# A change to a kernel

A Trainium2 kernel in raw Bass. Each change is traced through the code before it is run; then its result is given, and at the end why.

## The inputs

From the reference program:

~~~python
D_MODEL = 1024
BATCH = 1
SEQ = 512
DEPTH = 2
DEC_BATCH = 8
DEC_SEQ = 1
PAST_LEN = 4096
PAGE_SIZE = 128
N_A_LAYERS = DEPTH // 2
N_B_LAYERS = DEPTH - N_A_LAYERS
N_DENSE = (DEPTH + 1) // 2
N_MOE = DEPTH // 2
DN_HEADS = 6
DN_DK = 128
DN_DV = 128
DN_QK_DIM = DN_HEADS * DN_DK
DN_V_DIM = DN_HEADS * DN_DV
CONV_W = 4
CONV_DIM = 2 * DN_QK_DIM + DN_V_DIM
CHUNK = 64
MLA_HEADS = 6
Q_LORA = 384
KV_LORA = 256
QK_NOPE = 128
QK_ROPE = 64
V_HEAD = 128
ROPE_THETA = 10000.0
Q_BLOCK = 128
MLA_SCALE = (QK_NOPE + QK_ROPE) ** -0.5
N_MEM = 256
MEM_HEADS = 4
MEM_HD = 64
MEM_DIM = MEM_HEADS * MEM_HD
MIX_WIDTH = DN_V_DIM + MEM_DIM
IN_A = CONV_DIM + DN_V_DIM + 2 * DN_HEADS + MEM_DIM
IN_B = Q_LORA + MEM_DIM
D_FF = 2816
N_EXPERTS = 8
TOP_K = 2
D_FF_E = 1408
EPS = 1e-6
kernel_name = "yoco_gdn_mla_memory_decoder_step"
F32 = jnp.float32
~~~

The reference program's inputs, by name, type and shape:

~~~text
x_prompt: float32 [1, 512, 1024]
x_sample: float32 [8, 1, 1024]
cache_mem_k: float32 [2, 8, 256, 4, 64]
cache_mem_v: float32 [2, 8, 256, 4, 64]
cache_ckv: float32 [320, 128, 256]
cache_kpe: float32 [320, 128, 64]
state_delta: float32 [1, 8, 6, 128, 128]
state_conv: float32 [1, 8, 3, 2304]
page_table: int32 [8, 32]
mem_prompt: float32 [1, 256, 1024]
g_mix: float32 [2, 1024]
g_ffn: float32 [2, 1024]
g_final: float32 [1024]
w_in_a: float32 [1, 1024, 3340]
conv_w: float32 [1, 4, 2304]
a_log: float32 [1, 6]
dt_bias: float32 [1, 6]
g_onorm: float32 [1, 128]
w_in_b: float32 [1, 1024, 640]
g_qlora: float32 [1, 384]
w_q_b: float32 [1, 384, 1152]
g_kv: float32 [1024]
w_kv_a: float32 [1024, 320]
g_ckv: float32 [256]
w_uk: float32 [256, 6, 128]
w_uv: float32 [256, 6, 128]
g_mem: float32 [2, 1024]
w_mem_kv: float32 [2, 1024, 512]
w_out: float32 [2, 1024, 1024]
w_gate: float32 [1, 1024, 2816]
w_up: float32 [1, 1024, 2816]
w_down: float32 [1, 2816, 1024]
w_router: float32 [1, 1024, 8]
we_gate: float32 [1, 8, 1024, 1408]
we_up: float32 [1, 8, 1024, 1408]
we_down: float32 [1, 8, 1408, 1024]
~~~

## The kernel

This version passes the check below. Parts that the changes do not touch are left out, as marked.

~~~python
from contextlib import ExitStack
import concourse.bass as bass
from concourse import mybir
F32 = mybir.dt.float32
F32R = mybir.dt.float32r
U8 = mybir.dt.uint8
I32 = mybir.dt.int32
ALU = mybir.AluOpType
ACT = mybir.ActivationFunctionType
X = mybir.AxisListType.X
P = 128
D = 1024
KT = D // P
S = 512
NB = 8
T = S + NB
HALF = T // 2
HALVES = [(0, HALF), (HALF, T)]
NT = S // P
H = 6
HD = 128
CW = 4
QKV = 3 * H
CONV = QKV * HD
IN_A = CONV + H * HD + 2 * H + 256
MEM = 256
# ... lines 27 to 29 left out
KV = 256
ROPE = 64
QH = HD + ROPE
QHP = KV + ROPE
# ... lines 34 to 37 left out
PAGES = 32
GP = 8
NG = PAGES // GP
GROUPS = NB * NG
PSLOTS = 8
CHUNKS = GROUPS // 2
# ... lines 44 to 50 left out
GC = GP * QB
WS = 11
DS = 4
DENSE_WS = 8
GU_HIGH, D_HIGH = WS - DENSE_WS, 2
DENSE_USES = [len(range(s, 2 * FB, DENSE_WS)) for s in range(WS)]
# ... lines 57 to 65 stand in the diff
EX_LOADS = 2 * EX_PAIRS + 1
EX_AHEAD = 4
SS_AT = (NT + 1) * NE
# ... lines 69 to 77 left out
LENGTH_AT = [4, 6, 8, 10, 12, 14, 16] + [QKV + i for i in range(2 * H - 7)]
# ... lines 79 to 86 left out
YPARTS = [(0, 6 * P), (6 * P, D)]
# ... lines 88 to 90 left out
def build(nc, a, o):
    (y_prompt, y_sample, p_delta, p_conv, p_ckv, p_kpe, p_mem_k, p_mem_v, s_delta, s_conv, s_ckv, s_kpe) = o
    with ExitStack() as ctx:
# ... lines 94 to 100 left out
        def rounded(name, shape, over, at=0):
            return nc.alloc_sbuf_tensor_at(name, [P] + list(shape), F32R, offset=base[over] + at)[:]
# ... lines 103 to 106 left out
        hT = fixed("hT", [P, KT, T])
# ... lines 108 to 173 left out
        assert taken[0] <= shared, taken
# ... lines 175 to 181 left out
        assert taken[0] <= 600
        BGT = rstd[0:2 * H, :]
        arena_bytes = 102960
        arena = fixed("arena", [P, arena_bytes // 4])
        def place(at, *shape):
            n = 1
            for s in shape:
                n *= s
            assert at % 4 == 0 and at + 4 * n <= arena_bytes, (at, shape)
            v = arena[:, at // 4:at // 4 + n]
            if len(shape) == 2:
                v = v.rearrange("p (a b) -> p a b", a=shape[0])
            if len(shape) == 3:
                v = v.rearrange("p (a b c) -> p a b c", a=shape[0], b=shape[1])
            return v, at + 4 * n
        xtok, q = place(0, 5, D)
        gtok, q = place(q, D)
        cvtok, q = place(q, CONV)
        mtok, q = place(q, 2, D)
# ... lines 201 to 207 stand in the diff
        gdn0 = q
        U, q = place(q, 2, UW + 1)
        Y, q = place(q, 2, CONVW)
# ... lines 211 to 218 left out
        cout, _ = place(q, 2, 512)
        EG, q = place(q, S)
        DT, q = place(q, S)
        t1, _ = place(q, S)
# ... lines 223 to 233 stand in the diff
        d_ring, q = place(D_RING, DS, FB * P)
        def placed(name, q, *shape):
            _, end = place(q, *shape)
            return rounded(name, shape, "arena", q), end
        actH, q = placed("actH", 0, FB, T)
        actL, q = placed("actL", q, FB, T)
        hH, q = placed("hH", q, KT, T)
        hL = rounded("hL", [KT, T], "hT")
        d_high, q = placed("d_high", q, D_HIGH, FB * P)
        sg, q = place(q, 2, T)
        down_sum, q = place(q, 2, HALF)
        assert q <= D_RING
        square0, _ = place(0, KT, T)
        stream0, _ = place(FB * T * 4, KT, T)
        square1, _ = place(2 * FB * T * 4, KT, T)
        gu_high = rounded("gu_high", [GU_HIGH, KT, P], "w_ring", DENSE_WS * KT * P * 4)
        w_low = rounded("w_low", [WS, KT, P], "w_ring")
        d_low = rounded("d_low", [DS, FB * P], "arena", D_RING)
        xtok2, q = place(0, 5, D)
        gfin, q = place(q, D)
        back, _ = place(q, 10, D)
        htok, _ = place(q, 5, D)
        eact, q = placed("eact", q, FB, 2, SLOTS)
        eh, q = placed("eh", q, KT, 2, SLOTS)
# ... lines 258 to 260 left out
        yrow, q = place(q, 2, D)
        hrow, q = place(q, 2, D)
# ... lines 263 to 266 left out
        gu_at = [("arena", q + i * pair) for i in range(EX_SLOTS - 1)] + [("memkT", 0)]
        gu_slots = [both(f"gu_pair{i}", [KT, 2 * P], over, at) for i, (over, at) in enumerate(gu_at)]
        down_slots = [both(f"down_pair{i}", [FB, 2 * P], "w_ring", i * FB * 2 * P * 4) for i in range(EX_DOWN)]
        assert q % 32 == 0 and q + (EX_SLOTS - 1) * pair <= arena_bytes and EX_DOWN * FB * 2 == WS * KT
        ex_high = [rounded(f"ex_high{i}", [FB * P], "xT", i * FB * P * 4) for i in range(EX_HIGH)]
# ... lines 272 to 275 left out
        assert EX_HIGH * FB * P + (EX_OUT + 3) * SLOTS <= 2 * KT * T and base["hT"] == base["xT"] + KT * T * 4
        mq1, q = place(0, 2, T)
        after_mq1 = q
# ... lines 279 to 283 left out
        assert q - after_mq1 >= 4 * (TSLOTS - 1) * GP * QHP
# ... lines 285 to 288 left out
        mla0 = q
# ... lines 290 to 293 left out
        sq1, q = place(q, 3, T)
        rot, q = place(q, T)
# ... lines 296 to 302 stand in the diff
        Pa, q = place(q, NT, S)
        PTa, q = place(q, NT, S)
        page_slots, after_pages = place(mla0, PSLOTS - NG, GP * QHP)
        q = after_pages
        turned_last, after_pages = place(q, GP * QHP)
# ... lines 308 to 315 stand in the diff
        ring_slots = w_ring.rearrange("p s k c -> p (s k c)")[:, 0:NG * GP * QHP].rearrange("p (s c) -> p s c", s=NG)
        EARLY = NG // 2
        keys1 = w_ring.rearrange("p s k c -> p (s k c)")[:, EARLY * GP * QHP:EARLY * GP * QHP + NB * 2 * MEM].rearrange("p (n t c) -> p n t c", n=NB, t=2)
        assert EARLY * GP * QHP + NB * 2 * MEM <= NG * GP * QHP
        Wq = w_ring.rearrange("p s k c -> p (s k c)")[:, NG * GP * QHP:NG * GP * QHP + 2 * (CB + RB) * QB].rearrange("p (s c) -> p s c", s=2)
        assert NG * GP * QHP + 2 * (CB + RB) * QB <= WS * KT * P
# ... lines 322 to 325 left out
        def mem_space(at):
            Pm, q = place(at, 2, NT, MEM)
            PTm, q = place(q, 2, 2, S)
            prod, q = place(q, 2, MEM)
            Vb, q = place(q, NB, 2, MEM)
# ... lines 331 to 334 left out
        probs = [[qkv[:, 14 + 2 * i + t // 2, t % 2 * MEM:(t % 2 + 1) * MEM] for t in range(NT)] for i in range(2)]
        Pm1, PTm1, prod1, Vb1 = mem_space(mla0)
# ... lines 337 to 342 left out
        w_loaded = [sem(f"w_loaded{i}") for i in range(WS)]
        w_used = [sem(f"w_used{i}") for i in range(WS)]
# ... lines 345 to 361 left out
        h_ready = sem("h_ready")
# ... lines 363 to 377 left out
        samp_ready = sem("samp_ready")
# ... lines 379 to 423 left out
        h_high = sem("h_high")
        h_split = sem("h_split")
# ... lines 426 to 442 left out
        groups_used = sem("groups_used")
# ... lines 444 to 465 left out
        w_turn = [0]
        w_order = []
        loops = {}
        split_at = []
        loops["split_skip"] = 0
        top_user = {}
# ... lines 472 to 487 left out
        def filled(eng, key):
            b, _, s, v = result[key]
            eng.wait_ge(s, v)
            return bank[b]
        def bank_of(key):
            return bank[result[key][0]]
        def freed(eng, key):
            b, n, _, _ = result[key]
            eng.wait_ge(bank_free[b], n + 1)
        def weights_block(pe, key, rhs, spans, before=None):
            s = w_turn[0] % WS
            w_turn[0] += 1
            n = w_uses[s]
            w_uses[s] += 1
            w_order.append((key, s, n))
            pe.wait_ge(w_loaded[s], 16 * (n + 1))
            out = [claim(pe, (key, i), (w_used[s], n + 1)) for i in range(len(spans))]
            for kt in range(KT):
                if before is not None:
                    before(kt)
                for i, (lo, hi) in enumerate(spans):
                    mm = pe.matmul(out[i][:, 0:hi - lo], w_ring[:, s, kt, :], rhs[:, kt, lo:hi],
                                   start=(kt == 0), stop=(kt == KT - 1))
            mm.then_inc(w_used[s], 1)
        def split_parts(n):
            s, _, t, _ = split_at[n]
# ... lines 514 to 519 left out
        def block_used(eng, e, m, back=0):
            f0, w0, d0 = loops["dense"]
            if m < 2 * FB:
                s = m % DENSE_WS
                eng.wait_ge(w_used[s], e * DENSE_USES[s] + w0[s] + m // DENSE_WS + 1 - back * DENSE_USES[s])
# ... lines 525 to 545 left out
        def expert_loaded(eng, p, m):
            w0, d0, _ = loops["ex_loads"]
            if m < 2 * FB:
                j, _ = gu_load(m)
# ... lines 550 to 556 left out
        def expert_done(eng, p, m, back=0):
            eng.wait_ge(high_free, p * BLOCKS + (EX_HIGH + m + 1 - back * BLOCKS))
        block = ctx.enter_context(nc.Block())
        @block.tensor
        def _(pe):
# ... lines 562 to 569 left out
            def split_block(key, s, t, x_high, x_low, ready=None, late_ready=None):
                n, u = len(split_at), w_uses[s]
                w_uses[s] += 1
                w_order.append((key, s, u))
                split_at.append((s, u, t, top_user.get(t)))
                top_user[t] = s, u
                low, top = w_low[:, s], w_low[:, t]
                pe.wait_ge(split, n + 1 + loops["split_skip"])
                outs = [claim(pe, (key, i), (w_used[s], u + 1))[:, 0:HALF] for i in range(2)]
                for kt in range(KT):
                    if ready is not None:
                        ready(kt)
                    highs = [x_high[:, kt, lo:hi] for lo, hi in HALVES]
                    lows = [x_low[:, kt, lo:hi] for lo, hi in HALVES]
                    if late_ready is None:
                        mm = product(outs, low[:, kt, :], top[:, kt, :], lows, highs, kt == 0, kt == KT - 1)
                    else:
                        for out, x in zip(outs, highs):
                            pe.matmul(out, top[:, kt, :], x, start=(kt == 0), stop=False)
                        for out, x in zip(outs, highs):
                            pe.matmul(out, low[:, kt, :], x, start=False, stop=False)
                if late_ready is not None:
                    for kt in range(KT):
                        late_ready(kt)
                        for out, (lo, hi) in zip(outs, HALVES):
                            mm = pe.matmul(out, top[:, kt, :], x_low[:, kt, lo:hi], start=False, stop=(kt == KT - 1))
                mm.then_inc(w_used[s], 1)
# ... lines 597 to 663 left out
            for l in range(2):
                pe.wait_ge(mnT_ready, KT * (l + 1))
                for blk in range(4):
                    weights_block(pe, ("kv", l, blk), mnT[:, l], [(0, MEM)])
# ... lines 668 to 688 left out
                    mm = pe.matmul(b[0:n, t * n_cols:(t + 1) * n_cols], rstd[:, t * P:t * P + n], lane_of[:, 0:n_cols],
                                   start=True, stop=True)
                mm.then_inc(full(key), 1)
# ... lines 692 to 698 stand in the diff
                    i = LENGTH_AT.index(blk)
                    pe.wait_ge(l2_sq, i + 1)
                    for hf, (lo, hi) in enumerate(HALVES):
# ... lines 702 to 723 left out
            pe.wait_ge(cnew_ready, QKV)
            for g in range(5):
                n = min(4, QKV - 4 * g)
                b = claim(pe, ("cn", g))
                for j in range(n):
# ... lines 729 to 737 stand in the diff
            b = claim(pe, "skt")
            for h in range(H):
                mm = pe.matmul(b[rows_at(h), h // 4 * P:(h // 4 + 1) * P], qkv[:, H + h, T - QB:T], ident, start=True, stop=True)
# ... lines 741 to 744 left out
            def sample_reads(h):
                s = loops["state_slots"][h]
                b = claim(pe, "sk", pinned=7) if h == 0 else bank[7]
                pe.wait_ge(decayed, h + 1)
                for n in range(NB):
# ... lines 750 to 752 left out
                    if n == NB - 2:
                        mm.then_inc(w_used[s], 1)
# ... lines 755 to 886 left out
            def mem_out_rows(l, j):
# ... lines 888 to 895 left out
                mm.then_inc(full(("mo", l, j)), 1)
# ... lines 897 to 961 left out
            def dense_mixer(name, parts):
# ... lines 963 to 967 left out
                for e in range(parts):
                    for k in range(2 * FB):
                        s = k % DENSE_WS
                        _, low, top = block_parts(k)
                        pe.wait_ge(split, SPLIT_DENSE + e * BLOCKS + k + 1)
# ... lines 973 to 975 left out
                        for kt in range(KT):
                            if e == 0 and k == 0:
                                pe.wait_ge(h_split, PARTS_DENSE + kt + 1)
# ... lines 979 to 985 left out
                        mm.then_inc(w_used[s], 1)
                    pe.wait_ge(act_split, e * 2 * FB + 2 * FB + 1)
                    for i in range(KT):
                        _, low, top = block_parts(2 * FB + i)
                        pe.wait_ge(split, SPLIT_DENSE + e * BLOCKS + 2 * FB + i + 1)
# ... lines 991 to 1036 left out
            def mixed(kt):
                if kt < H:
                    pe.wait_ge(on_done, kt + 1)
                else:
                    freed(pe, ("mo", 0, 1))
                    pe.wait_ge(samp_ready, 1)
# ... lines 1043 to 1054 left out
            def kv_stream(kt):
                pe.wait_ge(h_ready, 2 * KT + kt + 1)
# ... lines 1057 to 1066 left out
            for blk in range(5):
                weights_block(pe, ("b", blk), stream1, HALVES, (lambda kt: pe.wait_ge(h_ready, 3 * KT + kt + 1)) if blk == 0 else None)
# ... lines 1069 to 1127 left out
            for h in range(H):
# ... lines 1129 to 1141 left out
                mm.then_inc(full(("ao", h)), 1)
# ... lines 1143 to 1196 left out
            for c in range(CHUNKS + 2):
# ... lines 1198 to 1204 left out
                for blk in range(CB + RB):
                    if c < CHUNKS:
# ... lines 1207 to 1211 left out
                    if 1 <= c <= CHUNKS and blk == 1:
                        largest_in_row(c - 1)
                    if 1 <= c <= CHUNKS and blk == 4:
# ... lines 1215 to 1217 left out
                if 1 <= c <= CHUNKS:
                    v = c - 1
                    pv = claim(pe, ("pv", v), (groups_used, 2 * v + 2), pinned=6 + v % 2)
                    for i in range(2 * GP):
                        values, _ = page_slot(2 * v + i // GP)
                        t, g = i % GP, i % 4
                        if t == 0:
                            pe.wait_ge(pexpT_ready, 2 * v + i // GP + 1)
                        mm = pe.matmul(pv[g * QB:(g + 1) * QB, 0:KV], pexpT[:, v % 2, i * QB:(i + 1) * QB],
                                       values[:, t * KV:(t + 1) * KV], start=(i < 4), stop=(i >= 2 * GP - 4))
                        if t == GP - 1:
                            mm.then_inc(groups_used, 1)
            lanes[0] = 8
            pe.wait_ge(olat_ready, NB)
            b = claim(pe, "ov")
            for h in range(H):
                for ct in range(2):
# ... lines 1235 to 1241 stand in the diff
            turn[0] = 0
            for hf in range(2):
                claim(pe, (("part", NORM_FFN1), hf), pinned=4 + hf)
# ... lines 1245 to 1247 left out
            def lane_parts(kt0):
                square_pair(NORM_FFN1, square2, kt0, 3 * KT + 5)
# ... lines 1250 to 1257 stand in the diff
            lanes[0] = 8
            turn[0] = 0
# ... lines 1260 to 1311 left out
            with pe.Fori(0, PASSES) as p:
                with pe.If(p < n_passes):
                    for m in range(2 * FB):
# ... lines 1315 to 1317 left out
                        _, low, top = expert_parts(m)
                        pe.wait_ge(split, p * BLOCKS + split0 + m + 1)
# ... lines 1320 to 1335 left out
                    for i in range(KT):
                        bk = 4 + i % 2
                        j, half = divmod(i, 2)
                        _, low, top = expert_parts(2 * FB + i)
                        pe.wait_ge(split, p * BLOCKS + split0 + 2 * FB + i + 1)
# ... lines 1341 to 1350 left out
        def _(dve):
# ... lines 1352 to 1356 left out
            def weights_low(n, skip=0):
                raw_block, low, top = split_parts(n)
                dve.wait_ge(high, skip + n + 1)
                dve.tensor_tensor(low, raw_block, top.bitcast(F32), ALU.subtract).then_inc(split, 1)
            def stream_low(low, src, top, nth):
                dve.wait_ge(h_high, nth + 1)
                dve.tensor_tensor(low, src, top.bitcast(F32), ALU.subtract).then_inc(h_split, 1)
            def norm(i, g, nth, new=True):
# ... lines 1365 to 1367 left out
                for kt in range(KT):
                    dve.scalar_tensor_tensor(out=hT[:, kt, :], in0=xT[:, kt, :], scalar=gains[:, kt, GAIN[g]:GAIN[g] + 1],
                                             in1=rstd, op0=ALU.mult, op1=ALU.mult).then_inc(h_ready, 1)
# ... lines 1371 to 1377 left out
            for l in range(2):
                for kt in range(KT):
                    b = filled(dve, ("memT", kt // 2))
                    dve.tensor_scalar(mnT[:, l, kt, :], b[:, (kt % 2) * MEM:(kt % 2 + 1) * MEM],
# ... lines 1382 to 1386 left out
            dve.tensor_copy(convw.rearrange("p a b -> p (a b)"), b[:, 0:QKV * 28]).then_inc(free("convw"), 1)
            for kt in range(KT):
                b = filled(dve, ("xT", kt))
                dve.tensor_copy(xT[:, kt, 0:S], b).then_inc(free(("xT", kt)), 1)
            b = filled(dve, "xTs")
# ... lines 1392 to 1398 stand in the diff
            link(dve.tensor_scalar(page_f, page_f, float(P // GP), run, ALU.mult, ALU.add))
            dve.tensor_copy(page_rows, page_f).then_inc(page_rows_ready, 1)
# ... lines 1401 to 1434 left out
            for blk in range(QKV):
# ... lines 1436 to 1441 left out
                for j in range(CW):
                    tap = convw[:, blk, 24 + j:25 + j]
                    if j == 0:
                        dve.tensor_scalar(y, u[:, 0:CONVW], tap, None, ALU.mult).then_inc(conv_y, 1)
                    else:
# ... lines 1447 to 1452 stand in the diff
                    gate_values()
                if blk == 4:
# ... lines 1455 to 1457 left out
                if blk - 2 in LENGTH_AT:
                    unit_length(LENGTH_AT.index(blk - 2))
# ... lines 1460 to 1465 stand in the diff
            dve.tensor_reduce(mask8, ident.rearrange("p (g k) -> p k g", k=QB)[:, QB - NB:QB, :], X, ALU.add)
            dve.tensor_tensor(qkp, qkv[:, 0:H, S:T], qkv[:, H:2 * H, S:T], ALU.mult).then_inc(qk_prod, 1)
# ... lines 1468 to 1480 left out
            for grp in range(2):
# ... lines 1482 to 1530 left out
                for c in range(NT):
                    cc = slice(c * P, (c + 1) * P)
                    for i, h in enumerate(heads):
                        b = filled(dve, ("o", h, c))
                        dve.tensor_copy(hT[:, h, cc], b[:, 0:P]).then_inc(free(("o", h, c)), 1)
# ... lines 1536 to 1547 left out
                if grp == 0:
# ... lines 1549 to 1554 left out
                    dve.tensor_tensor(hT[:, 0:H, S:T], sa, read[:, :, :, 0], ALU.add).then_inc(free("sk"), 1)
# ... lines 1556 to 1572 left out
            def mem_keys(l, n):
                _, _, Kb, prod, _ = mem_bufs[l]
# ... lines 1575 to 1591 left out
            def mem_sample_out(l):
# ... lines 1593 to 1601 left out
                dve.engine_nop().then_inc(samp_ready, 1)
# ... lines 1603 to 1622 left out
            def head_norm(h):
                for hf, (lo, hi) in enumerate(HALVES):
                    key = ("onr", h, hf)
                    b = filled(dve, key)
                    dve.tensor_tensor(hT[:, h, lo:hi], hT[:, h, lo:hi], b[:, 0:HALF], ALU.mult).then_inc(free(key), 1)
# ... lines 1628 to 1630 left out
            def to_stream(dst, kt, g):
                dve.tensor_scalar(dst[:, kt, :], xT[:, kt, :], gains[:, kt, GAIN[g]:GAIN[g] + 1], None, ALU.mult).then_inc(h_ready, 1)
            def low_stream(kt):
                dve.wait_ge(h_high, PARTS_DENSE + kt + 1)
                dve.tensor_tensor(hL[:, kt, :], stream0[:, kt, :], hH[:, kt, :].bitcast(F32), ALU.subtract).then_inc(h_split, 1)
# ... lines 1636 to 1639 left out
            def low_part(n):
                raw_block, low, top = block_parts(n % BLOCKS)
                dve.wait_ge(high, SPLIT_DENSE + n + 1)
# ... lines 1643 to 1819 left out
            def turn_rope(G):
# ... lines 1821 to 1823 left out
                _, kpe = page_slot(G)
                dve.transpose(turned[G % TSLOTS][:, GP * KV:GP * QHP], kpe)
            def turn_part(G, part):
                at = slice(part * GP * KV // 2, (part + 1) * GP * KV // 2)
                ckv, _ = page_slot(G)
# ... lines 1829 to 1835 left out
            for c in range(CHUNKS + 2):
# ... lines 1837 to 1867 left out
                if 1 <= c <= CHUNKS:
# ... lines 1869 to 1874 left out
                if 2 * c + 2 < GROUPS:
                    turn_part(2 * c + 2, 1)
                if 1 <= c <= CHUNKS:
# ... lines 1878 to 1881 left out
                if 2 * c + 3 < GROUPS:
# ... lines 1883 to 1885 left out
                if c >= 3 and c % 2:
# ... lines 1887 to 1896 left out
                    freed(dve, ("pvT", done))
                    for ct in range(2):
# ... lines 1899 to 1915 stand in the diff
                freed(dve, (("o", 1, blk), 1))
                to_stream(stream2, blk, NORM_FFN1)
            def over(v):
                return v.unsqueeze(2).to_broadcast([P, 5, NE])
            dve.memset(rtok, 1.0).then_inc(h_ready, 1)
# ... lines 1921 to 1923 left out
            dve.reciprocal(rtok, rtok).then_inc(h_ready, 1)
            dve.wait_ge(h_ready, 5 * KT + 2)
# ... lines 1926 to 1976 left out
            f0, _, _ = loops["experts"]
            split0 = SPLIT_EX
            per = EXPERT_USES
            for g in range(4):
                dve.wait_ge(h_high, PARTS_EX + g + 1)
# ... lines 1982 to 1993 left out
            with dve.Fori(0, PASSES) as p:
                with dve.If(p < n_passes):
                    def low_part(m):
                        raw_block, low, top = expert_parts(m)
                        dve.wait_ge(high, p * BLOCKS + split0 + m + 1)
# ... lines 1999 to 2017 left out
                    for g in range(4):
                        dve.wait_ge(h_high, p * 4 + PARTS_EX + 4 + g + 1)
# ... lines 2020 to 2048 left out
        def _(act):
# ... lines 2050 to 2057 left out
            def weights_high(n):
                s, u, _, before = split_at[n]
                raw_block, _, top = split_parts(n)
                act.wait_ge(w_loaded[s], 16 * (u + 1))
                if before is not None:
                    act.wait_ge(w_used[before[0]], before[1] + 1)
                act.activation(top, raw_block, ACT.Copy).then_inc(high, 1)
            def stream_high(top, src):
                act.activation(top, src, ACT.Copy).then_inc(h_high, 1)
            def squares(ready):
                for kt in range(KT):
                    ready(kt)
                    act.activation(hT[:, kt, :], xT[:, kt, :], ACT.Square).then_inc(sq_done, 1)
# ... lines 2071 to 2078 left out
            def stream_rms(i):
                parts(("part", i))
                rms(i, QB * D)
# ... lines 2082 to 2086 left out
            act.activation(memss, memss, ACT.Sqrt, bias=epst[:, 0:1], scale=1.0 / D).then_inc(mem_sq, 1)
            freed(act, "xTs")
            squares(lambda kt: None)
            for l in range(2):
# ... lines 2091 to 2094 left out
                for t in range(2):
                    b = filled(act, ("mtok", l, t))
                    act.activation(mkt[:, l, t, :], b[:, 0:MEM], ACT.Copy)
# ... lines 2098 to 2104 stand in the diff
                y = Y[:, blk % 2, :]
                act.activation(qkv[:, blk, 0:S], y[:, 0:S], ACT.Silu).then_inc(qkv_ready, 1)
                act.activation(qkv[:, blk, S:T], y[:, S + 3::CW], ACT.Silu).then_inc(qkv_ready, 1)
            def l2_root(blk):
# ... lines 2109 to 2111 left out
                for hf, (lo, hi) in enumerate(HALVES):
                    b = filled(act, ("l2", blk, hf))
                    act.activation(nr0[:, blk % 2, lo:hi], b[:, 0:HALF], ACT.Sqrt, bias=epst[:, 1:2] if q else epst[:, 0:1],
# ... lines 2115 to 2120 stand in the diff
                        act.wait_ge(conv_y, CW * (blk - 1))
                        act.wait_ge(cnew_ready, blk - 1)
                    copy(keys[0], u[:, 3:3 + HALF])
# ... lines 2124 to 2126 left out
                elif blk < QKV + H:
                    for hf, (lo, hi) in enumerate(HALVES):
                        copy(keys[hf], zs[:, blk - QKV, lo:hi], func=ACT.Silu)
                else:
                    for hf, (lo, hi) in enumerate(HALVES):
                        copy(keys[hf], mq0[:, blk - QKV - H, lo:hi])
# ... lines 2133 to 2139 left out
                if 1 <= blk <= QKV:
                    silu(blk - 1)
                if blk - 1 in LENGTH_AT:
                    l2_root(LENGTH_AT.index(blk - 1))
                if blk + 1 in LENGTH_AT:
                    i = LENGTH_AT.index(blk + 1)
# ... lines 2146 to 2164 left out
            act.wait_ge(conv_y, CW * QKV)
            act.wait_ge(cnew_ready, QKV)
            act.wait_ge(qkv_ready, 2 * QKV)
            def decay(h):
                s = loops["state_slots"][h]
                act.wait_ge(w_loaded[s], 16 * (loops["ring_before"][s] + 1))
# ... lines 2171 to 2174 left out
            def mask_keys(part):
                s = loops["mask_slots"][part]
                act.wait_ge(w_used[s], loops["ring_before"][s])
# ... lines 2178 to 2240 left out
            def mem_queries(l):
                b = filled(act, ("mqs", l))
                act.activation(mqst[0:NB, :], b[0:NB, 0:MEM], ACT.Copy).then_inc(free(("mqs", l)), 1)
# ... lines 2244 to 2263 left out
            def high_part(n):
                f0, w0, d0 = loops["dense"]
                e, m = divmod(n, BLOCKS)
                raw_block, _, top = block_parts(m)
                if m < 2 * FB:
                    s = m % DENSE_WS
                    act.wait_ge(w_loaded[s], e * 16 * DENSE_USES[s] + 16 * (w0[s] + m // DENSE_WS + 1))
# ... lines 2271 to 2275 left out
                if n < GU_HIGH:
                    s = DENSE_WS + (n + 1) % GU_HIGH
                    act.wait_ge(w_used[s], w0[s])
# ... lines 2279 to 2296 left out
            def square_of(dst, kt, nth):
                act.wait_ge(h_ready, nth + kt + 1)
                act.activation(dst[:, kt, :], xT[:, kt, :], ACT.Square).then_inc(sq_done, 1)
            freed(act, ("ds", H - 1, NT - 1))
            for h in range(H):
                act.activation(sqb[:, h, :], hT[:, h, :], ACT.Square).then_inc(on_sq, 1)
# ... lines 2303 to 2320 left out
            for kt in range(KT):
# ... lines 2322 to 2324 left out
                act.wait_ge(h_ready, KT + kt + 1)
                act.activation(hH[:, kt, :], stream0[:, kt, :], ACT.Copy).then_inc(h_high, 1)
# ... lines 2327 to 2348 left out
            for h in range(H):
# ... lines 2350 to 2359 left out
                copy(("ao", h), hT[:, h, 0:S])
# ... lines 2361 to 2364 left out
            for c in range(CHUNKS):
# ... lines 2366 to 2381 left out
                for half in range(2):
                    for a in range(QUAD):
                        src = pturn[half * QB:(half + 1) * QB, c % 2, :].rearrange("k (t a h) -> k t a h", t=GP, a=QUAD)[:, :, a, :]
# ... lines 2385 to 2408 stand in the diff
            for hf, (lo, hi) in enumerate(HALVES):
                copy((("part", NORM_FFN1), hf), rstd2[:, lo:hi])
            parts("rt_part")
            act.wait_ge(h_ready, 5 * KT + 1)
            b = filled(act, "rt")
            act.activation(rtok[:, 0:NT], b[:, SS_AT:SS_AT + 2 * NT:2], ACT.Sqrt, bias=epst[:, 0:1], scale=1.0 / (QB * D))
            act.activation(rtok[0:NB, NT:NT + 1], b[0:NB, SS_AT + 2 * NT:SS_AT + 2 * NT + 1], ACT.Sqrt, bias=epst[0:NB, 0:1],
                           scale=1.0 / (QB * D)).then_inc(sq_done, 1)
# ... lines 2417 to 2419 left out
            act.wait_ge(h_ready, 5 * KT + 2)
# ... lines 2421 to 2427 left out
            for g in range(4):
                b = filled(act, ("hx", g))
                act.activation(ehH[:, 2 * g:2 * g + 2, :], b[:, 0:2 * SLOTS].rearrange("p (a b) -> p a b", a=2), ACT.Copy).then_inc(h_high, 1)
# ... lines 2431 to 2439 left out
            with act.Fori(0, PASSES) as p:
                with act.If(p < n_passes):
                    def high_part(m):
                        raw_block, _, top = expert_parts(m)
                        expert_loaded(act, p, m)
                        act.wait_ge(high_free, p * BLOCKS + m + 1)
# ... lines 2446 to 2461 left out
                    for g in range(4):
                        act.wait_ge(hx, p * 4 + 4 + g + 1)
                        act.activation(ehH[:, 2 * g:2 * g + 2, :], bank[6 + g % 2][:, 0:2 * SLOTS].rearrange("p (a b) -> p a b", a=2),
                                       ACT.Copy).then_inc(h_high, 1)
# ... lines 2466 to 2482 left out
        def _(pool):
# ... lines 2484 to 2497 left out
            for l in range(2):
                for t in range(2):
                    freed(pool, ("mtok", l, t))
                    pool.dma_start(mem_out_k[l, t], mkt[:, l, t, :]).then_inc(mem_out, 16)
# ... lines 2502 to 2521 left out
            for g in range(5):
                n = min(4, QKV - 4 * g) * P
                cols = slice(g * 512, g * 512 + n)
                freed(pool, ("cn", g))
                pool.dma_start(p_conv[0, 0, :, cols], cout[0:3, g % 2, 0:n]).then_inc(co_out[g % 2], 16)
                pool.dma_start(s_conv[0, :, CW - 2, cols], cout[3:11, g % 2, 0:n]).then_inc(co_out[g % 2], 16)
# ... lines 2528 to 2584 left out
            def query_weights(n):
                if n >= 2:
                    pool.wait_ge(sc_done, NG * (n - 1))
# ... lines 2588 to 2592 left out
            for s in range(WS):
                if loops["projected"][s]:
                    pool.wait_ge(w_used[s], loops["projected"][s])
# ... lines 2596 to 2607 left out
            for G in range(PSLOTS, GROUPS):
                if G % NG == 0:
                    query_weights(G // NG)
                pool.wait_ge(groups_used, G - PSLOTS + 1)
# ... lines 2612 to 2634 left out
            with pool.Fori(0, PASSES) as p:
                with pool.If(p < n_passes):
                    pool.wait_ge(hx, p * 4 + 4)
                    pool.dma_start(hrow[0:ROWS], pass_rows(p + 1)).then_inc(hrow_in, 16)
                    pool.wait_ge(high_free, p * BLOCKS + EX_HIGH)
# ... lines 2640 to 2668 left out
        def _(sp):
            def load(dst, src, signal):
                sp.dma_start(dst, src).then_inc(signal, 16)
# ... lines 2672 to 2687 left out
            def weights(keys):
                for key in keys:
                    at, s, n = w_order.pop(0)
                    assert at == key
                    if n:
                        sp.wait_ge(w_used[s], n)
# ... lines 2694 to 2698 left out
                    elif kind == "a":
                        at = blk * P if blk < QKV + H else IN_A - MEM + (blk - QKV - H) * P
# ... lines 2701 to 2705 left out
                    elif kind == "ckv":
                        w = rows(a["w_kv_a"])[:, :, KV:KV + ROPE]
                        sp.dma_start(dst[:, :, 0:ROPE], w).then_inc(tables_in, 16)
                        sp.wait_ge(tables_in, 16)
# ... lines 2710 to 2716 left out
            sp.dma_start(g_on, a["g_onorm"].rearrange("l p -> p l"),
                         allow_slow_non_contiguous=True).then_inc(small_in, 16)
            sp.dma_start(g_ql, a["g_qlora"][0].rearrange("(k p) -> p k", p=P),
                         allow_slow_non_contiguous=True).then_inc(small_in, 16)
            sp.dma_start(g_ck, a["g_ckv"].rearrange("(k p) -> p k", p=P),
# ... lines 2722 to 2725 left out
            for j in range(GP):
                sp.dma_start(page_rows[j * P // GP:(j + 1) * P // GP, :],
                             a["page_table"].rearrange("n (g j) -> j (n g)", j=GP)[j].partition_broadcast(P // GP),
                             allow_slow_non_contiguous=True).then_inc(table_in, 16)
            weights([("a", i) for i in range(QKV + H + 2)])
# ... lines 2731 to 2737 stand in the diff
                ck = a["cache_mem_k"][l].rearrange("n (t p) h d -> n p t (h d)", p=P)
                for n in range(NB):
                    if n >= 2:
                        sp.wait_ge(kb_in[n % 2], 16 * (NB // 2 * l + n // 2))
# ... lines 2742 to 2747 left out
            def dense_mixer(name, parts, wg, wu, wd):
                f0, w0, d0 = loops[name]
                with sp.Fori(0, parts) as e:
                    for k in range(2 * FB):
                        s = k % DENSE_WS
                        sp.wait_ge(w_used[s], e * DENSE_USES[s] + w0[s] + k // DENSE_WS)
                        load(w_ring[:, s, :, :], (wu if k % 2 else wg)(e, k // 2), w_loaded[s])
                    for i in range(KT):
                        s, r = i % DS, i // DS
                        sp.wait_ge(d_used[s], e * 2 + d0[s] + r)
                        load(d_ring[:, s, :].rearrange("p (f c) -> p f c", f=FB), wd(e, i), d_loaded[s])
            freed(sp, ("ds", H - 1, NT - 1))
            sp.wait_ge(pd_out, 16 * H)
            memory_keys(0)
            memory_values(0)
            filled(sp, ("outer", H - 1, 1))
            weights([("o", 0, i) for i in range(3, 5)])
            sp.wait_ge(sd_out, 16 * H)
            weights([("o", 0, i) for i in range(5, KT)])
            filled(sp, ("mos", 0))
# ... lines 2768 to 2772 left out
            sp.wait_ge(d_used[DS - 1], loops["dense"][2][DS - 1] + 2 * DENSE_PARTS)
# ... lines 2774 to 2781 left out
            for s in range(WS):
                if loops["projected"][s]:
                    sp.wait_ge(w_used[s], loops["projected"][s])
# ... lines 2785 to 2788 left out
            for i in range(KT):
                k = ((i + 1) * KT * P - 1) // (GP * QHP)
                sp.wait_ge(groups_used, max(G for G in range(GROUPS) if G % PSLOTS == k) + 1)
                weights([("o", 1, i)])
            filled(sp, "ov")
            sp.wait_ge(rows_out, 16 * ZFILL)
            sp.wait_ge(ck_out, 16 * 10)
            load(gfin, a["g_final"].partition_broadcast(P), tables_in)
            w0, d0, _ = loops["ex_loads"]
            sp.wait_ge(spread, 160)
            for s in range(WS):
                sp.wait_ge(w_used[s], w0[s])
            sp.wait_ge(routed, 4)
            n_passes = sp.value_load(table[0:1, PASSES:PASSES + 1], min_val=1, max_val=PASSES)
            with sp.Fori(0, PASSES) as p:
                with sp.If(p < n_passes):
# ... lines 2805 to 2807 left out
                    for j in range(EX_LOADS):
                        s, r = j % EX_SLOTS, j // EX_SLOTS
                        sp.wait_ge(w_used[s], p * EX_USES[s] + w0[s] + r)
                        dst, _ = gu_slots[s]
# ... lines 2812 to 2817 left out
                    for s in range(EX_DOWN):
                        sp.wait_ge(d_used[s], p + d0[s])
                        load(down_slots[s][0], columns("we_down", s * 2 * P, (s + 1) * 2 * P), d_loaded[s])
            for t in range(NT + 1):
                sp.wait_ge(normed, t + 1)
# ... lines 2823 to 2826 left out
            sp.wait_ge(y_done, 16 * 5)
# ... lines 2828 to 2879 left out
~~~

## The check

Each version is built for the chip and then run in the instruction-level simulator with its race detector on. The run must end, and the outputs must be finite and agree with the reference within bounds. A version can fail by a data race, a semaphore race, a deadlock, NaN or inf, wrong values, a read of memory that it has not written, or a refusal by the build. The simulator fills memory that was never written with NaN and refuses most reads of bytes that still belong to an earlier tile.

## Change 1, to the kernel above

~~~diff
--- before.py
+++ after.py
@@ -57,9 +57,9 @@
 DENSE_USES[DENSE_WS:] = [0] * GU_HIGH
 BLOCKS = 2 * FB + KT
 SPLIT_AHEAD = 2
-SPLIT_DENSE, PARTS_DENSE = 0, 0
-SPLIT_O1, PARTS_O1 = 60, 8
-SPLIT_EX, PARTS_EX = 68, 17
+SPLIT_A, PARTS_A = 0, 0
+SPLIT_DENSE, PARTS_DENSE = 26, 8
+SPLIT_EX, PARTS_EX = 86, 16
 EXPERT_USES = [6, 5, 6, 5, 4, 4, 6, 6]
 EX_SLOTS, EX_DOWN, EX_HIGH, EX_OUT = 5, 4, 5, 4
 EX_PAIRS = FB // 2
@@ -201,7 +201,7 @@
         mnT, q = place(q, 2, KT, MEM)
         mscr, q = place(q, D)
         kvT, q = place(q, 2, 4, MEM)
-        mkt, q = place(q, 2, 2, MEM)
+        mkt, mkt_end = place(q, 2, 2, MEM)
         qkv, q = place(0, QKV, T)
         zs, q = place(q, H, T)
         mq0, q = place(q, 2, T)
@@ -223,11 +223,14 @@
         kbg, q = place(q, S)
         vn, q = place(q, 3, P)
         St, q = place(q, 3, P)
+        lmask_at = q
         lmw, q = place(q, 2 * LEVELS * P // 4)
         lmask = lmw.bitcast(U8).rearrange("p (l j) -> p l j", l=2 * LEVELS)
         sqb, q = place(gdn0, H, T)
         nrow, q = place(q, T)
         Vb0, _ = place(q, NB, 2, MEM)
+        assert mkt_end + KT * T * 4 <= lmask_at
+        hH0 = rounded("hH0", [KT, T], "arena", mkt_end)
         ktok = hT[:, KT - 1, 0:2 * P].rearrange("p (a c) -> p a c", a=2)
         vtok2 = Pm32.rearrange("p (a c) -> p a c", a=2)
         D_RING = arena_bytes // 32 * 32 - DS * FB * P * 4
@@ -296,7 +299,7 @@
         qlr, q = place(q, 3, T)
         rstd2, _ = place(q, T)
         stream1, _ = place(10400, KT, T)
-        square2, _ = place(mla0 + KT * T * 4, KT, T)
+        square2, _ = place(0, KT, T)
         stream2, _ = place(mla0, KT, T)
         knT, q = place(mla0, H, S)
         vtok, q = place(q, NT, H * P)
@@ -308,8 +311,6 @@
         turned3, _ = place(after_mq1, TSLOTS - 1, GP * QHP)
         turned = [turned3[:, k, :] for k in range(TSLOTS - 1)] + [turned_last]
         fourfold, _ = place(0, 4, 4 * QB)
-        oH1, q1 = placed("oH1", 5 * D * 4 - KT * T * 4, KT, T)
-        assert q1 <= after_mq1 + 2 * GP * QHP * 4
         wkT, q = place(q, H, 2 * P)
         wq8, q = place(after_pages, (CB + RB) * NB * H)
         zrow, q = place(q, ZCOLS)
@@ -692,7 +693,10 @@
             pe.wait_ge(lanes_ready, 2)
             lane_sums("ba_part", wba_lanes, hT, lambda kt: pe.wait_ge(h_ready, kt + 1))
             for blk in range(QKV + H + 2):
-                weights_block(pe, ("a", blk), hT, HALVES)
+                if blk == 0:
+                    split_block(("a", blk), 0, DENSE_WS, hH0, hL, lambda kt: pe.wait_ge(h_high, kt + 1), lambda kt: pe.wait_ge(h_split, kt + 1))
+                else:
+                    split_block(("a", blk), blk % DENSE_WS, DENSE_WS + blk % GU_HIGH, hH0, hL)
                 if blk == 0:
                     token_rows("ba", "ba_part", SEL)
                 if blk in LENGTH_AT:
@@ -729,9 +733,9 @@
                     mm = pe.transpose(b[0:11, j * P:(j + 1) * P], cnew[:, 4 * g + j, :], ident)
                 mm.then_inc(full(("cn", g)), 1)
             pe.wait_ge(l2_done, 2 * H)
-            t0 = w_turn[0]
-            loops["mask_slots"] = [(t0 + 3 + i) % WS for i in range(2)]
-            loops["state_slots"] = [(t0 + 5 + h) % WS for h in range(H)]
+            w_turn[0] = 1
+            loops["mask_slots"] = [4, 5]
+            loops["state_slots"] = [6, 7, 8, 9, 10, 0]
             loops["ring_before"] = list(w_uses)
             for s in loops["state_slots"]:
                 w_uses[s] += 1
@@ -1235,7 +1239,10 @@
                     mm = pe.matmul(b[:, h * NB:(h + 1) * NB], wuv[:, ct, h * P:(h + 1) * P], olat[:, ct, h * NB:(h + 1) * NB],
                                    start=(ct == 0), stop=(ct == 1))
             mm.then_inc(full("ov"), 1)
-            top_user.clear()
+            freed(pe, "ov")
+            freed(pe, ("ao", H - 1))
+            freed(pe, ("mo", 1, 1))
+            pe.wait_ge(samp_ready, 2)
             while w_turn[0] % WS:
                 w_turn[0] += 1
             lanes[0] = 4
@@ -1250,8 +1257,7 @@
                 pe.wait_ge(h_ready, 4 * KT + kt0 + 2)
                 lane_pair("rt_part", wrt_lanes, stream2, kt0)
             for blk in range(KT):
-                split_block(("o", 1, blk), blk, DENSE_WS + blk % 2, oH1, hL,
-                            (lambda kt: pe.wait_ge(h_split, PARTS_O1 + (KT + 1))) if blk == 0 else None)
+                weights_block(pe, ("o", 1, blk), hT, HALVES)
                 if blk in (3, 5, 7):
                     lane_parts(blk - 3)
             lane_parts(KT - 2)
@@ -1392,7 +1398,14 @@
             dve.tensor_copy(xT[:, :, S:T], b[:, 0:KT * NB].rearrange("p (k n) -> p k n", k=KT)).then_inc(free("xTs"), 1)
             freed(dve, "xTs")
             freed(dve, "convw")
+            weights_low(0)
+            weights_low(1)
             norm(NORM_MIX0, NORM_MIX0, 1)
+            for hf in range(2):
+                filled(dve, ("ba_part", hf))
+            for kt in range(KT):
+                stream_low(hL[:, kt, :], hT[:, kt, :], hH0[:, kt, :], kt)
+            weights_low(2)
             dve.wait_ge(table_in, 16 * GP)
             dve.tensor_copy(page_f, page_rows).then_inc(page_rows_ready, 1)
             dve.wait_ge(page_rows_ready, 1)
@@ -1447,6 +1460,7 @@
                         dve.wait_ge(conv_y, CW * blk + j)
                         dve.scalar_tensor_tensor(out=y, in0=u[:, j:j + CONVW], scalar=tap, in1=y, op0=ALU.mult,
                                                  op1=ALU.add).then_inc(conv_y, 1)
+                weights_low(blk + GU_HIGH)
                 if blk == 0:
                     gate_inputs()
                 if blk == 1:
@@ -1460,6 +1474,8 @@
             for blk in range(2 * H):
                 if LENGTH_AT[blk] + 2 >= QKV:
                     unit_length(blk)
+                    if QKV + GU_HIGH + blk - H < QKV + H + 2:
+                        weights_low(QKV + GU_HIGH + blk - H)
             dve.wait_ge(l2_done, 2 * H)
             dve.wait_ge(act_split, 1)
             dve.tensor_scalar(later, incl, -1.0, -NEG, ALU.add, ALU.mult)
@@ -1899,17 +1915,9 @@
                         ins = dve.tensor_tensor(olat[:, ct, done:H * NB:NB], otmp[:, ct, :], tot, ALU.mult)
                     ins.then_inc(olat_ready, 1)
                     dve.wait_ge(olat_ready, done + 1)
-                if c == CHUNKS - 1:
-                    for kt in range(KT):
-                        cols = slice(0, S if kt < H else T)
-                        stream_low(hL[:, kt, cols], hT[:, kt, cols], oH1[:, kt, cols], PARTS_O1 + kt)
             b = filled(dve, "ov")
             dve.tensor_copy(hT[:, 0:H, S:T], b[:, 0:H * NB].rearrange("p (h n) -> p h n", h=H)).then_inc(free("ov"), 1)
-            weights_low(0, 2 * BLOCKS)
-            stream_low(hL[:, 0:H, S:T], hT[:, 0:H, S:T], oH1[:, 0:H, S:T], PARTS_O1 + KT)
             for blk in range(KT):
-                if blk + 1 < KT:
-                    weights_low(0 + blk + 1, 2 * BLOCKS)
                 for hf in range(2):
                     add_to_stream((("o", 1, blk), hf), blk, hf)
                 freed(dve, (("o", 1, blk), 0))
@@ -2098,7 +2106,12 @@
                     act.activation(memv[:, l, t, :], b[:, MEM:2 * MEM], ACT.Copy).then_inc(free(("mtok", l, t)), 1)
                 if l == 0:
                     rms(NORM_MIX0, QB * D)
-            act.wait_ge(h_ready, KT)
+                    weights_high(0)
+                    weights_high(1)
+            for kt in range(KT):
+                act.wait_ge(h_ready, kt + 1)
+                stream_high(hH0[:, kt, :], hT[:, kt, :])
+            weights_high(2)
             parts("ba_part")
             def silu(blk):
                 act.wait_ge(conv_y, CW * (blk + 1))
@@ -2115,6 +2128,8 @@
                                    scale=float(HD) if q else 1.0).then_inc(free(("l2", blk, hf)), 1)
             for blk in range(QKV + H + 2):
                 keys = [(("a", blk), hf) for hf in range(2)]
+                if blk + GU_HIGH < QKV + H + 2:
+                    weights_high(blk + GU_HIGH)
                 if blk < QKV:
                     u = U[:, blk % 2, :]
                     if blk >= 2:
@@ -2385,24 +2400,12 @@
                         dst = pexpT[a * QB:(a + 1) * QB, c % 2, half * GC:(half + 1) * GC].rearrange("k (t j) -> k t j", t=GP)[:, :, 0:HS]
                         ins = act.activation(dst, src, ACT.Copy)
                     ins.then_inc(pexpT_ready, 1)
-                if c == CHUNKS - 2:
-                    for kt in range(KT):
-                        if kt == H:
-                            act.wait_ge(samp_ready, 2)
-                        stream_high(oH1[:, kt, 0:S] if kt < H else oH1[:, kt, :], hT[:, kt, 0:S] if kt < H else hT[:, kt, :])
                 if c % 2:
                     act.wait_ge(pexp_ready, n + 1)
                     if n >= 2:
                         filled(act, ("pvT", n - 2))
                     copy(("pv", c - 1), pvs2[n % 2], scale=corr[:, n % 2:n % 2 + 1])
-            act.wait_ge(groups_used, GROUPS - NG)
-            weights_high(0)
-            weights_high(0 + 1)
-            freed(act, "ov")
-            stream_high(oH1[:, 0:H, S:T], hT[:, 0:H, S:T])
             for kt in range(KT):
-                if kt + 2 < KT:
-                    weights_high(0 + kt + 2)
                 freed(act, (("o", 1, kt), 0))
                 freed(act, (("o", 1, kt), 1))
                 act.activation(square2[:, kt, :], xT[:, kt, :], ACT.Square).then_inc(sq_done, 1)
@@ -2731,7 +2734,10 @@
             weights([("o", 0, i) for i in range(3)])
             for h in range(H):
                 s = loops["state_slots"][h]
-                sp.wait_ge(w_used[s], loops["ring_before"][s])
+                if s < DENSE_WS:
+                    sp.wait_ge(w_used[s], loops["ring_before"][s])
+                else:
+                    filled(sp, (("a", QKV + H + 1), 1))
                 load(state_of(h).rearrange("p (n v) -> p n v", n=NB), a["state_delta"][0, :, h].rearrange("n k v -> k n v"), w_loaded[s])
             def memory_keys(l):
                 Kb = mem_bufs[l][2]
~~~

### Trace

1. The diff, in order.
 - Constants: `SPLIT_A` and `PARTS_A` are 0; dense bases become 26 and 8, expert bases 86 and 16.
 - `mkt_end` is saved. `hH0` (F32R, 8×520) is placed there in the arena, with an assert against `lmask_at`.
 - `square2` moves to arena byte 0; `oH1` goes.
 - PE: the 26 "a" blocks become `split_block`. `w_turn`, mask and state slots become literals. Before the o1 projection, `top_user.clear()` gives way to four waits, and o1 becomes `weights_block` on `hT`.
 - DVE: `weights_low` and `stream_low` move to the "a" phase; the o1 ones go.
 - ACT: `weights_high` and `stream_high` move likewise.
 - SP: state loads into slots 8 to 10 wait on the last "a" block.

2. Counter bases. The "a" phase gives 26 increments of `high` and `split`, and 8 of `h_high` and `h_split`. FB is 2816/(2·128) = 11 if the dense phase has two parts, which fits the old `SPLIT_O1` of 60: BLOCKS = 30, two parts = 60. Dense therefore starts at 26 and ends at 86. Its stream adds 8, giving 16. The old 17 included the ninth o1 piece, now removed. All four numbers agree.

3. Are all 26 low parts issued? Before the loop: 0, 1, 2. In the QKV loop `weights_low(blk + GU_HIGH)` gives 3 to 20. `LENGTH_AT` is [4,6,8,10,12,14,16,18,19,20,21,22]; the tail runs for index 6 to 11 and gives 21+index−6, limited below 26, so 21 to 25. ACT issues 0, 1, 2, then 3 to 25 at trips 0 to 22. Both orders ascend.

4. Slots. The kv blocks take slots 0 to 7 with use 0. Block "a" 0 takes raw slot 0 at use 1, top slot 8; block 3 takes raw 3, top 8. `weights_high(0)` waits `w_loaded[0] >= 32`; SP loads after `w_used[0] >= 1`, from kv block (0,0). Slots 8 to 10 have no kv user; the old a0 landed in 8 with n = 0, so they are free at that point. `weights_high(3)` waits for block 0 through `top_user`, so top 8 is not overwritten while read. Low parts overwrite raw in place only after `high`, and SP reloads only after `w_used`. The chain closes for each slot.

5. Could the start deadlock? DVE `weights_low(0)` waits for ACT, which issues high 0 and 1 after `rms(NORM_MIX0...)`. Those need a reloaded slot 0 or 1, hence kv (0,0) and (0,1). ACT has already passed `filled(act, ("mtok", 0, t))`, which comes from the l=0 kv values. DVE's next call, `norm`, needs that rms anyway. No printed edge returns to DVE's later code.

6. `hL` lies on `hT`. Does `stream_low` destroy `hT` under a reader? Readers are PE's `lane_sums("ba_part", ...)` and ACT's `stream_high`. DVE first waits `filled(dve, ("ba_part", hf))` for both halves, and `stream_low` waits `h_high >= kt+1`. The subtraction is elementwise over its own bytes. PE issues ba_part before block 0, so its fill does not wait on the split. Block 0 waits each `h_high` and then each `h_split`; later blocks follow in PE order. ACT still sees `h_ready` 8 before `parts("ba_part")` overwrites `rstd`. Both readers are covered.

7. A middle trip, blk 10. ACT `weights_high(13)` waits for block 10. PE block 10 needs low 10, issued on DVE trip 7 and dependent on ACT trip 7. PE after block 10 waits `l2_sq` 4, tied to ACT trip 9 through `blk + 1 in LENGTH_AT`. DVE's `unit_length(3)` on trip 12 needs ACT trip 11's root, which needs PE block 11, whose low came on DVE trip 8. No cycle.

8. The tail is tighter. Low 21 follows `unit_length(6)`, needing ACT trip 17. Low 22 follows index 7, L = 18, root on trip 19, needing block 19. Low 23 follows L = 19, trip 20, block 20, whose low 20 came in the main loop. Low 24 follows trip 21 and block 21; low 25 follows trip 22 and block 22. Each needed low is issued earlier, so the drain ends.

9. Slots after the projection. The old `w_turn` was 8+26 = 34, which is 1 mod 11: o0's first three blocks take slots 1, 2, 3, masks 4, 5, states 6 to 10 and 0. The literals equal that. `ring_before` is 0 for slots 8 to 10, which would wait for nothing, but SP now waits `filled(sp, (("a", QKV + H + 1), 1))`, the last block's `w_used`. Decay waits `w_loaded[8] >= 16`, its first load. Slots 6, 7 and 0 use their own counts.

10. Bytes of `hH0`. xtok 20480, gtok to 24576, cvtok 33792, mtok 41984, mnT 58368, mscr 62464, kvT 70656, mkt 74752. `hH0` is 74752 to 91392. qkv, zs and mq0 end at 54080, so they do not touch it. EG, DT, kbg, vn and St add 9216 bytes, so the assert needs their start at 82176 or more. The places on lines 211 to 218 are left out; an early-live one beyond 74752 would collide. Two [2, T] buffers behind Y (ending near 63 KB) would stop around 71 KB, but the order is hidden. `cout` writes follow "cn" fills, which PE produces after every "a" block.

11. DVE reaches `later`, `mask8` and `qkp` after `l2_done`, possibly before blocks 24 and 25 finish. It also waits `act_split` 1; that increment and the placements are left out. No printed line puts those outputs within `hH0`.

12. The o1 input. `hT[:, 0:H, 0:S]` is covered by freed ("ao", H-1), sample columns by freed "ov", memory rows by freed ("mo", 1, 1) and `samp_ready` 2. Loads into slots 0 to 7 keep their `groups_used` waits; the `while w_turn[0] % WS` loop aligns to slot 0.

13. `square2` at 0 to 16640 covers mq1, fourfold and turned buffers. ACT writes block kt after both halves of ("o", 1, kt) are freed, which lies behind PE's last PV product and DVE's earlier work. `gfin` starts at 20480, clear of it. `xtok2` shares byte 0; its writers are left out, while PE's printed reads of `square2` end at `lane_parts(KT - 2)`. `oH1` leaves no printed reference.

14. Weighing: counters, slots, tails and the new waits all agree. The riskiest new access is ACT's write of `hH0` in the arena, bounded below by `mkt_end` and above by the `lmask_at` assert, with a hidden layout between. PE's read of in-place `hL` closes by `filled(dve, ("ba_part", hf))` and `h_split`. The forecast is a pass, with a race on hidden arena buffers as the main remaining risk.

Verdict before the run: it passes the check (chance of passing: 77 in 100).

### Result

The version passed the check. It also gave the right result on a Trainium2 chip.

## Why change 1 passed

A near version read memory that it had not written, or went out of bounds:

~~~text
RuntimeError: Attempt to read data for sbuf tensor w_low_56 (id: 39) accessed memory that's potentially conflicting with
  - w_ring (line 95, 
~~~

From that version to this one:

~~~diff
--- before.py
+++ after.py
@@ -1475,6 +1475,6 @@
                 if LENGTH_AT[blk] + 2 >= QKV:
                     unit_length(blk)
-                    if LENGTH_AT[blk] + GU_HIGH + 3 < QKV + H + 2:
-                        weights_low(LENGTH_AT[blk] + GU_HIGH + 3)
+                    if QKV + GU_HIGH + blk - H < QKV + H + 2:
+                        weights_low(QKV + GU_HIGH + blk - H)
             dve.wait_ge(l2_done, 2 * H)
             dve.wait_ge(act_split, 1)
~~~

The easiest place to break is DVE's tail, which must issue the last low parts in order. `split` only counts: PE waits `split, n + 1 + loops["split_skip"]`, while `weights_low(n)` increments it whichever n it wrote. The main loop (`blk + GU_HIGH`, GU_HIGH = 3) ends at 20.

The tail runs for indices 6 to 11, where LENGTH_AT is 16, 18, 19, 20, 21, 22. `QKV + GU_HIGH + blk - H` is 15 + index, giving 21, 22, 23, 24, 25; 26 is barred.

The near version used `LENGTH_AT[blk] + GU_HIGH + 3`: 22, 24 and 25. It never wrote 21 or 23. Its `weights_low(22)` made the 22nd increment of `split`, exactly what PE's block 21 waits for. That block then reads slot 5 (21 % 8) through `w_low`, where the bytes of the current load were written as `w_ring`. The message names a `w_low` read conflicting with `w_ring`. Block 21 is likely the reader, since the message prints neither block nor slot.

The rule comes from the code and the message: a counted increment does not identify the part, and for most reads in the simulator the bytes must last have been written under the name read. ACT's matching order, 3 to 25 on trips 0 to 22, keeps `high` aligned.

The trace in hindsight. The forecast was right. Step 3 decided it by enumerating the tail as "21+index−6" up to 25; step 8 then showed that each of these arrives without a cycle. Recounted, both hold. Step 10 rested on left-out placements and estimated where the buffers behind Y end; step 11 rested on the unseen `act_split` increment, and step 13 on the unseen writers of `xtok2`. The simulator pass settles for the checked run that no hidden arena buffer collides detectably with `hH0` and that `xtok2` does not race `square2`; the right result on the chip is separate evidence for that run only.

To carry over. When a producer that increments one counter is spread over an irregular schedule such as `LENGTH_AT`, list every index it issues across main loop and tail, and check that none is skipped and the order matches the consumer's waits.
